# A change to a kernel

A Trainium2 kernel in raw Bass. Each change is traced through the code before it is run; then its result is given, and at the end why.

## The inputs

From the reference program:

~~~python
D_MODEL = 2048
BATCH = 1
SEQ = 256
DEPTH = 2
HEAD_DIM = 128
N_HEADS_A = D_MODEL // HEAD_DIM
N_KV_A = 4
ROT_DIM = HEAD_DIM // 4
IDX_HEADS = 16
IDX_DIM = 64
IDX_ROT = IDX_DIM // 4
TOPK_MAX = 256
N_HEADS_B = D_MODEL // HEAD_DIM
N_KV_B = 4
BLOCK_Q = 128
PLE_DIM = 256
ROPE_THETA = 500000.0
LN_EPS = 1e-5
N_A_LAYERS = DEPTH // 2
N_B_LAYERS = DEPTH - N_A_LAYERS
ALPHA = (2.0 * DEPTH) ** 0.25
BETA = (8.0 * DEPTH) ** -0.25
WIDTH_A = N_HEADS_A * HEAD_DIM
KVW_A = N_KV_A * HEAD_DIM
SPLITS_A = tuple(int(c) for c in np.cumsum([WIDTH_A, KVW_A, KVW_A, WIDTH_A, IDX_HEADS * IDX_DIM, IDX_DIM]))
COLS_A = WIDTH_A + 2 * KVW_A + WIDTH_A + IDX_HEADS * IDX_DIM + IDX_DIM + IDX_HEADS
WIDTH_B = N_HEADS_B * HEAD_DIM
KVW_B = N_KV_B * HEAD_DIM
DEPTH_2 = 1
MIX_WIDTH = D_MODEL
MLA_WIDTH = D_MODEL // 2
HGRN_WIDTH = MIX_WIDTH - MLA_WIDTH
MLA_HEADS = 8
MLA_V_DIM = MLA_WIDTH // MLA_HEADS
MLA_NOPE_DIM = 128
MLA_ROPE_DIM = 64
MLA_Q_RANK = D_MODEL // 4
N_MOD = 6
def setup_inputs(seed=0):
    out = dict(first_inputs(seed))
    for name, value in second_inputs(seed + 1).items():
        if name != "x":
            out[name + "_2"] = value
    return out
def setup_inputs(seed=0):
    import zlib
    import numpy as np
    out = dict(_drawn_inputs(seed))
    spreads = {}
    factors = {'b_mod_2': 3.718,
     'post_mix_g_2': 4.153,
     'pre_mlp_g_2': 4.052,
     'post_mlp_g_2': 4.531,
     'q_norm_g_2': 8.0,
     'kv_norm_g_2': 8.0,
     'hgrn_norm_g_2': 18.612,
     'hgrn_lb_logits_fwd_2': 4.75,
     'hgrn_lb_logits_bwd_2': 4.359}
    for name, (base, spread) in spreads.items():
        noise = np.random.default_rng([zlib.crc32(name.encode()), seed]).standard_normal(out[name].shape)
        drawn = base * np.exp(spread * noise) if base else spread * noise
        out[name] = __import__('jax').numpy.asarray(drawn.astype(out[name].dtype))
    for name, factor in factors.items():
        out[name] = (out[name] * factor).astype(out[name].dtype)
    return out
~~~

## The kernel

This version passes the check below. Parts that the changes do not touch are left out, as marked.

~~~python
from collections import defaultdict, namedtuple
from contextlib import ExitStack
import concourse.bass as bass
from concourse import mybir
F32 = mybir.dt.float32
F32R = mybir.dt.float32r
I32 = mybir.dt.int32
U8 = mybir.dt.uint8
ACT = mybir.ActivationFunctionType
ALU = mybir.AluOpType
AXX = mybir.AxisListType.X
P = 128
RB = 2
# ... lines 14 to 16 left out
HD = 128
NH = 16
NKV = 4
GROUP = NH // NKV
# ... lines 21 to 30 left out
HH = 8
LEVELS = 8
WORDS = 24704
RING = 3
# ... lines 35 to 67 left out
    for n, (name, units, mods, kq, width) in enumerate(STAGES):
# ... lines 69 to 82 left out
PLAN = plan()
def raw_plan():
    at, slots, counts, before = 0, [], [], []
    last, n = [-1] * 4, [0] * 4
    for st in PLAN.values():
        places = range(3 if st.name in THREE_RAW else 4)
        for _ in range(4 * st.units + sum(st.mods)):
# ... lines 90 to 96 left out
    return slots, counts, before, sorted((last[k], k) for k in range(4))
RAW_SLOT, RAW_COUNT, RAW_BEFORE, RAW_LAST = raw_plan()
def quarter_at(st, u, j):
    return st.q0[u] + j + LEAD[st.mods[u]][j]
# ... lines 101 to 107 left out
class Lane:
# ... lines 109 to 111 left out
    def at(self, key="step"):
        return self.base.get(key, 0) + self.n[key]
    def did(self, ins):
        ins.then_inc(self.step, 1)
        self.n["step"] += 1
    def sync(self):
        self.eng.wait_ge(self.step, self.at())
    def link(self, ins):
        self.did(ins)
        self.sync()
    def loop(self, count, per, body, first=0):
# ... lines 123 to 153 left out
def crossed(x, half, flip=False):
    (plane, _), d = x.ap[1], 0
# ... lines 156 to 158 left out
def build(nc, d, out):
    ctx = ExitStack()
    with ctx:
# ... lines 162 to 164 left out
        def _(eng):
            sync_program(nc, eng, m, d, out)
        @block.gpsimd
        def _(eng):
            pool_program(nc, eng, m, d)
        @block.scalar
        def _(eng):
            scalar_program(nc, eng, m, d)
        @block.vector
        def _(eng):
            vector_program(nc, eng, m, d)
        @block.tensor
        def _(eng):
            tensor_program(nc, eng, m, d)
def memory(nc, ctx, d, out):
# ... lines 180 to 184 left out
    def sem(name):
        return ctx.enter_context(nc.semaphore(name))
    arena = nc.alloc_sbuf_tensor("arena", [P, WORDS], F32)
    base = nc.lookup_mloc(arena).addr
    def at(name, word, shape, dt=F32):
# ... lines 190 to 195 left out
    raw_arena = nc.alloc_sbuf_tensor("raw", [P, 4, 2048], F32)
    raw_base = nc.lookup_mloc(raw_arena).addr
    m.raw = raw_arena
# ... lines 199 to 204 left out
    m.hi, m.lo = sb("w_high", [P, RING, 2048], F32R), sb("w_low", [P, RING, 2048], F32R)
    m.xh, m.xl = sb("x_high", [P, KT, T], F32R), sb("x_low", [P, KT, T], F32R)
# ... lines 207 to 216 left out
    m.st = sb("stats", [P, RB, 4, 6])
    m.mv = sb("mean_var", [P, 2 * RB, 2])
    m.rstd = sb("rstd", [P, 2 * RB])
    m.msq = sb("mean_square", [P, 2 * RB])
    m.x_sq = sb("x_square_sums", [P, RB, 4])
    m.dummy = sb("credit_word", [P, 1])
    m.res = at("residual", 0, [P, RB, D])
# ... lines 224 to 228 left out
    m.x0t = at("x_t", 0, [P, KT, T])
    m.pa = at("proj_a", 4096, [P, RB, 6224])
# ... lines 231 to 244 left out
    m.a_rs = at("a_inverse_sum", 3904, [P, NKV, RB, GROUP])
# ... lines 246 to 250 left out
    m.pb = at("proj_b", 4096, [P, RB, 5120])
# ... lines 252 to 290 left out
    m.a_og = at("a_out_gated", 1792, [P, 2, RB, GROUP * HD])
    m.b_sp = [at(f"b_softplus_{c}", w, [P, 2, GROUP * HD]) for c, w in enumerate((19712, 21248, 18176, 14336))]
    m.b_sp2 = [at(f"b_softplus_late_{c}", w, [P, GROUP * HD]) for c, w in enumerate((20736, 22272, 19200, 17408))]
    m.b_og = at("b_out_gated", 20736, [P, 2, RB, GROUP * HD])
# ... lines 295 to 298 left out
    m.mix = at("mix", 4096, [P, RB, D])
# ... lines 300 to 305 left out
    m.ur = at("u_rows", 16384, [P, 2, RB, 512])
    m.z_pg = at_raw("z_row_post", 2048 * RAW_LAST[0][1], [P, D])
# ... lines 308 to 314 stand in the diff
    m.s_raw_used = sem("raw_used")
    m.s_w_high = sem("w_high")
    m.s_w_used = sem("w_used")
    m.s_x_high_ready = sem("x_high_ready")
    m.s_x_low_ready = sem("x_low_ready")
    m.s_y_ready = sem("y_ready")
# ... lines 321 to 326 stand in the diff
    m.s_rows2_landed = sem("rows2_landed")
    m.s_gain_rows_landed = sem("gain_rows_landed")
# ... lines 329 to 331 left out
    m.s_out_stored = sem("out_stored")
# ... lines 333 to 343 left out
    m.s_first_rows = sem("first_rows_whole")
# ... lines 345 to 351 left out
    m.s_mlp_done = sem("mlp_done")
# ... lines 353 to 389 left out
    m.s_b_ogr = sem("b_ogr")
# ... lines 391 to 447 left out
    m.s_g_free = [sem(f"product_free_{b}") for b in range(2)]
# ... lines 449 to 451 left out
ROWS_TWO = ((0, 0), (0, 1), (1, 0), (1, 1), (0, 2), (1, 2), (0, 3), (1, 3))
ROWS_THREE = ((0, 0), (0, 1), (0, 2), (1, 0), (1, 1), (1, 2), (0, 3), (1, 3))
# ... lines 454 to 472 left out
def sync_program(nc, sp, m, d, out):
    lane = Lane(sp, m.s_pe_step)
    def load_quarter(st, u, j, src):
        at = quarter_at(st, u, j)
# ... lines 477 to 479 left out
        sp.dma_start(m.raw[:, k, 0:st.kq * st.width], src).then_inc(m.s_landed[k], 16)
    def load_tile(at, src):
        sp.wait_ge(m.s_raw_used, RAW_BEFORE[at] + 5)
        k = RAW_SLOT[at]
        sp.dma_start(m.raw[:, k, :], src).then_inc(m.s_landed[k], 16)
    def load_unit(name, u, after=()):
        st = PLAN[name]
# ... lines 487 to 493 left out
    def gemm(name, before_tail=None, next_too=True, after=()):
        st = PLAN[name]
        def turn(i):
            load_unit(name, 2 * i + 1, after)
            load_unit(name, 2 * i + 2, after)
# ... lines 499 to 504 left out
        gemm_turns(st, turn, tail)
    def bring(tile, src, s):
# ... lines 507 to 513 stand in the diff
        bring(m.posi[:, 0:RB], d.positions.rearrange("o (r p) -> p (o r)", p=P), m.s_pos_landed)
        bring(m.posi[:, RB:2 * RB], d.positions_2.rearrange("o (r p) -> p (o r)", p=P), m.s_pos_landed)
    bring(m.rot[:], d.rates, m.s_pos_landed)
    bring(m.cond[:], rows(d.c, D), m.s_cond_landed)
    bring(m.const[:], d.consts, m.s_const_landed)
# ... lines 519 to 526 left out
    def x_rows_in():
        sp.wait_ge(m.s_a_done, NKV)
        bring(m.res[:], d.x.rearrange(tokens, p=P), m.s_x_landed)
    def norm_rows(layer):
        def gain():
            if layer:
                sp.wait_ge(m.s_b_done, NKV)
# ... lines 534 to 555 left out
    bring(m.res_d.rearrange(tokens, p=P), m.res[:], m.s_res_stored)
    def unit_by_unit(name):
        for u in range(1 if name == "c_f" else 0, PLAN[name].units):
            load_unit(name, u)
            if name == "c_f" and u in (1, 2):
                sp.wait_ge(m.s_w_used, 4 * PLAN["c_f"].g0 + 8)
# ... lines 562 to 566 left out
    sp.wait_ge(m.s_m_pmt, 3)
    unit_by_unit("c_oh")
    sp.wait_ge(m.s_h_am, 2 * HH)
    bring(m.cond[:], rows(d.c, D), m.s_cond_landed)
    unit_by_unit("c_om")
    def x_rows():
        sp.wait_ge(m.s_m_done, MH + 2)
        sp.wait_ge(m.s_mod_stored, 48)
        bring(m.x_pg[:], rows(m.mod_d[2 * D:3 * D], D), m.s_gain_rows_landed)
        bring(m.x_g1[:], rows(m.mod_d[4 * D:5 * D], D), m.s_gain_rows_landed)
        sp.wait_ge(m.s_res_stored, 16)
        bring(m.res[:], m.res_d.rearrange(tokens, p=P), m.s_res2_landed)
        bring(m.x_sh[:], rows(m.mod_d[3 * D:4 * D], D), m.s_rows2_landed)
    x_rows()
    mlp = PLAN["mlp"]
    for u in range(mlp.units):
        load_unit("mlp", u)
# ... lines 584 to 593 stand in the diff
               (m.s_m_done, 2), (m.s_ple_free, 1)]
    credits += [(s, 1) for s in m.s_g_free + m.s_t_free]
    for n, (s, k) in enumerate(credits):
# ... lines 597 to 600 left out
    nc.gpsimd.tensor_copy(m.a_ikd[:, :, 0, :], m.pa[:, :, 6144:6208]).then_inc(m.s_a_k_t, 1)
    nc.gpsimd.tensor_copy(m.a_ikd[:, :, 1, :], m.pa[:, :, 6144:6208]).then_inc(m.s_a_k_t, 1)
# ... lines 603 to 605 left out
def scalar_program(nc, act, m, d):
    lane = Lane(act, m.s_act_step)
    def high(st, u, js=range(4), aside=None):
        n = st.kq * st.width
        for j in js:
            at = quarter_at(st, u, j)
            act.wait_ge(m.s_landed[RAW_SLOT[at]], 16 * RAW_COUNT[at])
            act.wait_ge(m.s_w_used, 4 * (st.g0 + u) + j + 5 - RING)
            act.activation(m.hi[:, slot(st, u, j), 0:n], m.raw[:, RAW_SLOT[at], 0:n], ACT.Copy).then_inc(m.s_w_high, 1)
            if aside:
                aside(j)
    def high_unit(name, u, js=range(4), aside=None):
        high(PLAN[name], u, js, aside)
    def product(st, i, k):
        act.wait_ge(m.s_w_used, 4 * (st.g0 + 2 * i + k) + 8)
# ... lines 621 to 629 left out
    def gemm(name, take, next_too=True, late=0, aside=None):
        st = PLAN[name]
        def by(u):
            return aside and (lambda j: aside(4 * u + j + 4 - RING))
        def turn(i):
            high_unit(name, 2 * i + 1, range(3), by(2 * i))
            take(st, i, 0)
            high_unit(name, 2 * i + 1, [3], by(2 * i))
            high_unit(name, 2 * i + 2, range(3), by(2 * i + 1))
            take(st, i, 1)
            high_unit(name, 2 * i + 2, [3], by(2 * i + 1))
# ... lines 641 to 653 left out
    def keep(tile, col, func=ACT.Copy):
        def take(st, i, k):
            src = product(st, i, k)
            act.activation(tile[:, :, bass.ds(col + st.width * (2 * i + k), st.width)], src, func).then_inc(m.s_g_free[k], 1)
# ... lines 658 to 660 left out
    def high_columns(k0, uses):
        for q in range(uses):
            n = lane.n["T"]
            act.wait_ge(m.s_t_full[n % 2], n // 2 + 1)
            act.activation(m.xh[:, k0 + 2 * q:k0 + 2 * q + 2, :], m.t[:, n % 2, :].rearrange("p (k t) -> p k t", k=2), ACT.Copy)\
               .then_inc(m.s_x_high_ready, 1)
            lane.n["T"] += 1
    def head_columns(k0, uses):
        for q in range(uses):
            n = lane.n["T"]
            act.wait_ge(m.s_t_full[n % 2], n // 2 + 1)
            act.activation(m.xh[:, k0 + 2 * q:k0 + 2 * q + 2, :], m.t[:, n % 2, :].rearrange("p (k t) -> p k t", k=2), ACT.Identity, scale=m.h_ng[:])\
               .then_inc(m.s_x_high_ready, 1)
            lane.n["T"] += 1
    def std(first=0, last=RB):
        lane.n["var"] += 1
        act.wait_ge(m.s_var_ready, lane.n["var"])
        act.activation(m.rstd[:, first:last], m.msq[:, first:last], ACT.Sqrt).then_inc(m.s_std_ready, 1)
    def row_high(items, some):
        for i in some:
            rb, c = items[i]
            n = lane.n["T"]
            act.wait_ge(m.s_t_full[n % 2], n // 2 + 1)
# ... lines 684 to 690 stand in the diff
    mod_bias(0, MODS_FIRST)
    act.wait_ge(m.s_cond_landed, 16)
    act.activation(m.cond[:], m.cond[:], ACT.Silu).then_inc(m.s_cond_ready, 1)
# ... lines 694 to 698 left out
    def index_aside(b):
        if b == KEYS_AT:
            act.wait_ge(m.s_a_ktp, 1)
            act.activation(m.a_ikt[:], m.u[:, 1, 0:T], ACT.Copy).then_inc(m.s_a_k_copied, 1)
        t = b - DOTS_AT
        if 0 <= t < IDX_PAIRS:
            if t >= 2:
                act.wait_ge(m.s_a_idx_done, t - 1)
            for hh, bank in enumerate((m.t[:, 1, 0:384], m.u[:, 1, 0:384])):
                act.wait_ge(m.s_a_dots, t + 1)
                act.activation(m.a_rl[:, t % 2, hh], bank, ACT.Relu, scale=IDX_D ** -0.5 * IDX_H ** -0.5).then_inc(m.s_a_relu, 1)
        t = b - DOTS_AT + 1
        if 0 <= t < IDX_PAIRS:
            act.wait_ge(m.s_a_iqt, t + 1)
            act.activation(m.a_iqt[:, t % 2], m.t[:, 0, 0:T], ACT.Copy).then_inc(m.s_a_iqc, 1)
    gemm("a_qkv", keep(m.pa, 0), aside=index_aside)
    def exps(c):
        act.wait_ge(m.s_a_nmax, c + 1)
        lg0, lg1 = logits(m, c)
        for hh in range(GROUP):
            for rb, x in enumerate((lg0[:, hh], lg1[:, hh])):
                act.activation(x, x, ACT.Exp, bias=m.a_nm[:, c, rb, hh:hh + 1], accum_out=m.a_sum[:, c, rb, hh:hh + 1]).then_inc(m.s_a_p, 1)
    def a_scores_aside(b):
        if b == A_KEYS_AT:
            act.wait_ge(m.s_a_ktp, 2)
            act.activation(m.a_kt[:].rearrange("p (a k) t -> p a (k t)", a=2), m.t[:], ACT.Copy).then_inc(m.s_a_k_copied, 1)
        t = b - A_DOTS_AT
        if 0 <= t < PAIRS:
            act.wait_ge(m.s_a_z, t + 1)
            for hh, bank in enumerate((m.t[:, 1], m.u[:, 1])):
                h = HD * (2 * t + hh)
                act.activation(m.pa[:, 0, h:h + HD], bank[:, 0:HD], ACT.Copy, scale=HD ** -0.5).then_inc(m.s_a_zc, 1)
                act.activation(m.a_l1[:, 2 * t + hh], bank[:, HD:3 * HD], ACT.Copy, scale=HD ** -0.5).then_inc(m.s_a_zc, 1)
        t = b - A_DOTS_AT + 1
        if 0 <= t < PAIRS:
            act.wait_ge(m.s_a_qtp, t + 1)
            act.activation(m.a_qt[:, t % 2], m.t[:, 0, :], ACT.Copy).then_inc(m.s_a_qtc, 1)
        if b >= A_DOTS_AT + 4 and (b - A_DOTS_AT) % 2 == 0 and b < A_DOTS_AT + 10:
            exps((b - A_DOTS_AT) // 2 - 2)
    gemm("a_gate", keep(m.pa, 3072, ACT.Silu), late=2, aside=a_scores_aside)
    def head_high(bank, h):
# ... lines 740 to 746 stand in the diff
            act.wait_ge(m.s_a_ptp, i + 1)
            if c >= 2:
                act.wait_ge(m.s_a_o, c - 1)
            act.activation(m.a_pt[c % 2][:, n], m.g[:, i % 4, :], ACT.Copy).then_inc(m.s_a_ptc, 1)
# ... lines 751 to 761 left out
    def norm_and_embed(name_out, name_ple, layer):
        gemm(name_out, nothing, late=3)
        rows_in(name_ple)
        def gate(st, i, k):
            if (layer, 2 * i + k) == (1, 3):
                act.wait_ge(m.s_first_rows, 3)
# ... lines 768 to 772 left out
    def rows_in(name, between=None):
# ... lines 774 to 846 left out
        st = PLAN["ple1"]
# ... lines 848 to 910 left out
    def by_rows(name, first, tile, func, col, slots, ahead):
        st, done = PLAN[name], first
# ... lines 913 to 931 left out
        st = PLAN[name]
# ... lines 933 to 951 left out
    for q, bank in enumerate((m.u[:, 0], m.u[:, 1], m.g[:, 3])):
# ... lines 953 to 1008 left out
    for b in range(8):
        u, j = divmod(b, 4)
        for rb in range(RB):
            mla_slot(2 * b + rb)
        if b % 2:
            k = (b // 2) % 2
            act.wait_ge(m.s_w_used, 4 * (oh.g0 + u) + 4 + j + 1)
            act.activation(m.mix[:, :, 512 * (b // 2):512 * (b // 2) + 512], m.g[:, 2 * k:2 * k + 2, :], ACT.Copy).then_inc(m.s_g_free[k], 1)
        st, v = (oh, b + 3) if b + 3 < 8 else (om, b - 5)
# ... lines 1018 to 1030 left out
    def whole(rb):
        std(rb, rb + 1)
        for c in range(4):
            act.wait_ge(m.s_x_added, 4 * rb + c + 1)
            act.activation(m.mix[:, rb, 512 * c:512 * c + 512], m.res[:, rb, 512 * c:512 * c + 512], ACT.Square, accum_out=m.x_sq[:, rb, c:c + 1]).then_inc(m.s_x_sq, 1)
        std(rb, rb + 1)
# ... lines 1037 to 1044 stand in the diff
    row_high(ROWS_THREE, [5, 6, 7])
    mlp = PLAN["mlp"]
    def mlp_high(q, k, js=range(4)):
        high(mlp, 8 * q + k, js)
    def squares(q, k):
        act.wait_ge(m.s_w_used, 4 * (mlp.g0 + 8 * q + k) + 8)
# ... lines 1051 to 1053 left out
    def u_high(q, k):
        for half in range(2):
            b = (mlp_t0 + half) % 2
            act.wait_ge(m.s_t_full[b], (mlp_t0 + half) // 2 + 4 * q + k + 1)
            act.activation(m.uh[:, 4 * k + 2 * half:4 * k + 2 * half + 2, :], m.t[:, b, :].rearrange("p (k t) -> p k t", k=2), ACT.Copy)\
               .then_inc(m.s_x_high_ready, 1)
    mlp_t0 = lane.n["T"]
    def quarter(q, last):
        for k in range(8):
            if k == 4:
                mlp_high(q, 5, [0])
                u_high(q, 3)
                mlp_high(q, 5, [1, 2])
            elif k < 7 or not last:
                mlp_high(q, k + 1, range(3))
            if k < 4:
                squares(q, k)
            if last and k == 4:
                mod_store(3, MODS_MIXER, MODS_LAST)
            if 1 <= k <= 3:
                u_high(q, k - 1)
            if k < 7 or not last:
# ... lines 1076 to 1082 stand in the diff
    def low(st, u, js=range(4), aside=None):
        n = st.kq * st.width
        for j in js:
            at = quarter_at(st, u, j)
            dve.wait_ge(m.s_w_high, 4 * (st.g0 + u) + j + 1)
            r = slot(st, u, j)
            dve.tensor_tensor(m.lo[:, r, 0:n], m.raw[:, RAW_SLOT[at], 0:n], m.hi[:, r, 0:n].bitcast(F32), ALU.subtract).then_inc(m.s_raw_used, 1)
# ... lines 1090 to 1094 left out
    def low_unit(name, u, js=range(4), aside=None):
        low(PLAN[name], u, js, aside)
    def mod_tile(tile, at):
        dve.wait_ge(m.s_landed[RAW_SLOT[at]], 16 * RAW_COUNT[at])
        w = m.raw[:, RAW_SLOT[at], :]
        stt(w, w, 1.0, m.cond[:], ALU.mult, ALU.mult, accum_out=m.modc[:, tile:tile + 1]).then_inc(m.s_raw_used, 1)
# ... lines 1101 to 1111 left out
    def gemm(name, take=None, next_too=True, late=0, aside=None):
        st = PLAN[name]
# ... lines 1114 to 1118 left out
        def turn(i):
            low_unit(name, 2 * i + 1, range(3), by(2 * i))
            after(i, 0)
            low_unit(name, 2 * i + 1, [3], by(2 * i))
            low_unit(name, 2 * i + 2, range(3), by(2 * i + 1))
            after(i, 1)
            low_unit(name, 2 * i + 2, [3], by(2 * i + 1))
# ... lines 1126 to 1154 left out
        st = PLAN[name]
# ... lines 1156 to 1158 left out
    def rope(x, heads, half, rates, rb, tmp, out=None):
# ... lines 1160 to 1162 left out
        by = [tmp[:, c, 0:heads * 2 * half].rearrange("p (h a e) -> p h a e", h=heads, a=2) for c in range(2)]
# ... lines 1164 to 1168 left out
    def inverse_std(first=0, last=RB):
        lane.n["std"] += 1
        dve.wait_ge(m.s_std_ready, lane.n["std"])
        lane.link(dve.reciprocal(m.rstd[:, first:last], m.rstd[:, first:last]))
    def row_low(items, i):
        rb, c = items[i]
        n = lane.n["T"]
        dve.wait_ge(m.s_x_high_ready, lane.n["xh"] + 1)
        k, t = slice(4 * c, 4 * c + 4), slice(P * rb, P * rb + P)
        dve.tensor_tensor(m.xl[:, k, t], m.t[:, n % 2, :].rearrange("p (k t) -> p k t", k=4), m.xh[:, k, t].bitcast(F32), ALU.subtract)\
           .then_inc(m.s_t_free[n % 2], 1)
        lane.n["T"] += 1
        lane.n["xh"] += 1
    def spread(n_chunks):
        for rb in range(RB):
            lane.did(dve.bn_aggr(m.mv[:, rb, :], m.st[:, rb, 0:n_chunks, :]))
        lane.sync()
    def mean_square():
        mean, var = m.mv[:, 0:RB, 0], m.mv[:, 0:RB, 1]
        lane.link(dve.tensor_tensor(m.msq[:, 0:RB], mean, mean, ALU.mult))
        stt(m.msq[:, 0:RB], m.msq[:, 0:RB], RMS_EPS, var, ALU.add, ALU.add).then_inc(m.s_var_ready, 1)
    def row_mean_square(rb):
        mean, var = m.mv[:, rb, 0:1], m.mv[:, rb, 1:2]
        lane.link(dve.tensor_tensor(m.msq[:, rb:rb + 1], mean, mean, ALU.mult))
        stt(m.msq[:, rb:rb + 1], m.msq[:, rb:rb + 1], RMS_EPS, var, ALU.add, ALU.add).then_inc(m.s_var_ready, 1)
    def chunk(c):
        return slice(512 * c, 512 * c + 512)
    def rows_in(normalise, following, whole):
# ... lines 1197 to 1214 left out
        row_low(ROWS_TWO, 7)
    def arriving(normalise, following):
        for c in range(4):
            normalise(c)
            if c in (0, 3):
# ... lines 1220 to 1226 stand in the diff
        lane.n["xh"] += 1
        low_unit("a_idx", 0, [c])
    dve.wait_ge(m.s_pos_landed, 48)
    lane.link(dve.tensor_copy(m.posf[:], m.posi[:]))
    na = ROT_A + ROT_I
    for rb in range(RB):
# ... lines 1233 to 1241 left out
    dve.tensor_scalar(m.turns[:], m.turns[:], -1.0, 1.5707963267948966, ALU.mult, ALU.add).then_inc(m.s_angles_ready, 1)
# ... lines 1243 to 1246 left out
    for rb in range(RB):
# ... lines 1248 to 1281 left out
    for rb in range(RB):
# ... lines 1283 to 1288 left out
        for lg, first, last in ((lg0, 0, P), (lg1, P, 384)):
# ... lines 1290 to 1296 left out
    gemm("a_gate", late=2, aside=a_scores_aside)
    def head_low(bank, h):
        xl, xh = (x[:, bass.ds(h, 1), :].rearrange("p k t -> p (k t)") for x in (m.xl, m.xh))
        return dve.tensor_tensor(xl, m.t[:, bank, T:2 * T], xh.bitcast(F32), ALU.subtract)
# ... lines 1301 to 1307 stand in the diff
        dve.wait_ge(m.s_a_o, c + 1)
# ... lines 1309 to 1315 stand in the diff
    products_kept("a_gate")
    a_gated(0)
    a_gated(1)
    group_low(0, m.s_a_xh, m.s_a_done)
    low_unit("a_out", 0, [2])
# ... lines 1321 to 1326 left out
    def norm_and_embed(name_out, name_ple, layer):
        def add(st, i, k):
# ... lines 1329 to 1334 left out
            stt(m.res[:, :, chunk(u)], m.res[:, :, chunk(u)], ALPHA, m.g[:, 2 * k:2 * k + 2, :], ALU.mult, ALU.add).then_inc(m.s_g_free[k], 1)
# ... lines 1336 to 1338 left out
        gemm(name_out, add, late=3)
# ... lines 1340 to 1350 left out
        def whole(rb):
            x = m.res[:, rb, chunk(3)]
            if rb == 0:
                dve.wait_ge(m.s_first_rows, 1 + layer)
                lane.link(stt(x, x, ALPHA, m.g[:, 2, :], ALU.mult, ALU.add))
            else:
                product_done(st_out, 1, 1)
                stt(x, x, ALPHA, m.g[:, 3, :], ALU.mult, ALU.add).then_inc(m.s_g_free[1], 1)
                dve.wait_ge(m.s_g_free[1], st_out.s0 // 2 + 3)
            lane.link(dve.bn_stats(m.st[:, rb, 3, :], x))
            lane.link(dve.bn_aggr(m.mv[:, rb, :], m.st[:, rb, 0:4, :]))
            dve.tensor_scalar(m.msq[:, rb:rb + 1], m.mv[:, rb, 1:2], LN_EPS, None, ALU.add).then_inc(m.s_var_ready, 1)
            if rb == 0:
                dve.wait_ge(m.s_rows_landed, 32 * (layer + 1))
            centred(rb, 0)
            inverse_std(rb, rb + 1)
            shifted(rb, 0)
# ... lines 1368 to 1405 left out
    def magnitudes(c):
        for out, z in zip((m.b_sp[c], m.b_sp2[c]), scores(m, c)):
            stt(out[:], z, -1.0, z, ALU.mult, ALU.min).then_inc(m.s_b_abs, 1)
    def softplus(c):
        dve.wait_ge(m.s_b_l, 2 * c + 2)
        for out, z in zip((m.b_sp[c], m.b_sp2[c]), scores(m, c)):
            stt(out[:], z, 0.0, out[:], ALU.max, ALU.add).then_inc(m.s_b_spr, 1)
    def less_later(c):
        z01, z2 = scores(m, c)
        for n, z in enumerate((z2, z01[:, 0], z01[:, 1])):
            dve.wait_ge(m.s_b_sfx, 3 * c + n + 1)
            dve.tensor_tensor(z, z, m.g[:, (3 * c + n) % 4, :], ALU.subtract).then_inc(m.s_b_a1, 1)
# ... lines 1418 to 1424 stand in the diff
            magnitudes((b - 5) // 2)
        if b == 9:
# ... lines 1427 to 1527 left out
    def decayed(h, group):
        dve.wait_ge(m.s_h_ex, 4 * h + 2 * group + 2)
        for l in range(4):
            half = P >> (4 * group + l)
# ... lines 1532 to 1542 left out
    def heads_slot(n):
# ... lines 1544 to 1555 left out
        if p >= 0 and s == 3:
            banks = m.u if p == HH - 1 else m.t
# ... lines 1558 to 1611 left out
    for q, bank in enumerate((m.u[:, 0], m.u[:, 1], m.g[:, 3])):
# ... lines 1613 to 1635 left out
    for rb in range(RB):
# ... lines 1637 to 1654 left out
    for rb in range(RB):
# ... lines 1656 to 1699 left out
    def add_row(b, rb):
# ... lines 1701 to 1705 left out
        else:
            dve.wait_ge(m.s_w_used, 4 * om.g0 + 4 + b + 1)
            dve.tensor_tensor(x, x, m.g[:, 2 * k + 1, :], ALU.add).then_inc(m.s_g_free[k], 1)
            dve.wait_ge(m.s_g_free[k], (om.s0 + b) // 2 + 2)
# ... lines 1710 to 1713 left out
    for k in range(2):
        dve.wait_ge(m.s_g_free[k], om.s0 // 2 + 1)
# ... lines 1716 to 1729 left out
    def mix_gain(c):
        x = m.mix[:, :, chunk(c)]
        lane.did(dve.tensor_tensor(x, x, m.x_pg[:, chunk(c)].unsqueeze(1).broadcast_to((P, RB, 512)), ALU.mult))
# ... lines 1733 to 1745 stand in the diff
    def second(rb):
        dve.wait_ge(m.s_x_sq, 4 * rb + 4)
        lane.link(dve.tensor_reduce(m.msq[:, rb:rb + 1], m.x_sq[:, rb, :], AXX, ALU.add))
        dve.tensor_scalar(m.msq[:, rb:rb + 1], m.msq[:, rb:rb + 1], 1.0 / D, RMS_EPS, ALU.mult, ALU.add).then_inc(m.s_var_ready, 1)
        inverse_std(rb, rb + 1)
    def mlp_normed(rb, c):
        o = m.mix[:, rb, chunk(c)]
        lane.link(stt(o, m.res[:, rb, chunk(c)], m.rstd[:, rb:rb + 1], m.x_g1[:, chunk(c)], ALU.mult, ALU.mult))
        dve.tensor_tensor(o, o, m.x_sh[:, chunk(c)], ALU.add).then_inc(m.s_y_ready, 1)
# ... lines 1755 to 1757 left out
    mix_gain(0)
    add_row(6, 0)
    mix_gain(1)
# ... lines 1761 to 1779 stand in the diff
    mlp_normed(1, 1)
    row_low(ROWS_THREE, 3)
    mlp_normed(1, 2)
    row_low(ROWS_THREE, 4)
# ... lines 1784 to 1789 left out
    mlp = PLAN["mlp"]
    dve.wait_ge(m.s_cond_ready, 2)
    t0, x0 = lane.n["T"], lane.n["xh"]
    def hidden_low(q, k):
        for half in range(2):
            b = (t0 + half) % 2
            dve.wait_ge(m.s_x_high_ready, x0 + 8 * q + 2 * k + half + 1)
# ... lines 1797 to 1799 left out
    def hidden_quarter(q, last):
        for k in range(8):
# ... lines 1802 to 1811 left out
            if k < 7 or not last:
                low(mlp, 8 * q + k + 1, [3])
            if k >= 4:
                if last and k == 7:
                    dve.wait_ge(m.s_rows2_landed, 64)
# ... lines 1817 to 1822 stand in the diff
                ins = dve.tensor_tensor(y, y, products, ALU.add) if q else dve.tensor_copy(y, products)
                ins.then_inc(m.s_g_free[k % 2], 1)
                if last:
                    dve.wait_ge(m.s_g_free[k % 2], mlp.s0 // 2 + 4 * q + k // 2 + 2)
                    for rb in range(RB):
                        lane.did(dve.bn_stats(m.st[:, rb, k - 4, :], m.y[:, rb, chunk(k - 4)]))
    def gain_chunk(c):
        y = m.y[:, :, chunk(c)]
# ... lines 1831 to 1850 stand in the diff
                a, w = slice(P * rb, P * rb + P), (slot(st, u, j), slice(st.width * kk, st.width * kk + st.width))
                bank = m.g[:, 2 * pair + rb, 0:st.width]
                parts = ((xh, m.hi), (xh, m.lo), (xl, m.hi))
                for n, (x, wt) in enumerate(parts):
# ... lines 1855 to 1866 stand in the diff
    def unit(st, u, half_s, pair, xh=m.xh, xl=m.xl, aside=None):
        pe.wait_ge(m.s_g_free[pair], half_s + 1)
        for j in range(4):
            quarter(st, u, j, pair, 4 * j, j == 0, j == 3, xh, xl)
# ... lines 1871 to 1888 stand in the diff
        def pair(i, first=None):
            for k in range(2):
# ... lines 1891 to 1921 left out
    def arriving(x, y_total, per_chunk):
        def go(st):
            n, y = lane.n["T"], lane.n["y"]
            pe.wait_ge(m.s_g_free[0], st.s0 // 2 + 1)
# ... lines 1926 to 1931 left out
            for c in range(4):
                for b in range(2):
                    pe.wait_ge(m.s_t_free[b], (n + 2 * c + 2 + 1 - b) // 2 + 1)
# ... lines 1935 to 1941 stand in the diff
            pe.wait_ge(m.s_y_ready, y + i + 1)
            b = bank_for_columns()
            for kt in range(4):
                ins = pe.transpose(m.t[:, b, P * kt:P * kt + P], x[:, rb, 512 * c + P * kt:512 * c + P * kt + P], m.ident)
            ins.then_inc(m.s_t_full[b], 1)
        def begin():
            nonlocal n, y
            n, y = lane.n["T"], lane.n["y"]
            turn(0)
# ... lines 1951 to 1961 stand in the diff
        return begin, go
    def columns_split():
# ... lines 1964 to 1966 left out
    def pieces(dst, src, n, sem):
        for a in range(n):
            ins = pe.transpose(dst(a), src(a), m.ident)
# ... lines 1970 to 1978 stand in the diff
        for kv in range(NKV):
            for rb in range(RB):
                c = T * (kv % 2) + P * rb
                ins = pe.transpose(banks[:, kv // 2, c:c + P], src[:, rb, col0 + HD * kv:col0 + HD * kv + HD], m.ident)
# ... lines 1983 to 2031 left out
    def probs_transposed(c):
        pe.wait_ge(m.s_a_p, 2 * GROUP * (c + 1))
        lg0, lg1 = logits(m, c)
        for n, (lg, first) in enumerate(((lg0, 0), (lg1, 0), (lg1, P))):
            i = 3 * c + n
            if i < 4:
                pe.wait_ge(m.s_g_free[i // 2], (gate.s0 + gate.units) // 2 + 1)
            else:
                pe.wait_ge(m.s_a_ptc, i - 3)
# ... lines 2041 to 2049 stand in the diff
            pe.matmul(banks[:, 1, h], probs[1][:, h], v[0], start=True, stop=False)
            ins = pe.matmul(banks[:, 1, h], probs[2][:, h], v[1], start=False, stop=True)
# ... lines 2052 to 2058 stand in the diff
        attend_group(c, [m.a_pt[c % 2][:, n] for n in range(3)], v, (m.s_a_ptc, 3 * c + 3), m.s_a_done, m.s_a_o)
    def a_columns(c):
        group_columns(c, m.a_og, m.s_a_ogr, m.s_a_ogt)
# ... lines 2062 to 2072 left out
    def groups_arriving(done, last_columns):
        def go(st):
            for j in range(4):
                pe.wait_ge(done, j + 1)
# ... lines 2077 to 2080 left out
    def norm_and_embed(name_out, name_ple, layer, first, last=None):
        begin, go = rows_arriving(m.res, ROWS_TWO)
# ... lines 2083 to 2129 left out
        first, second = m.b_sp[c], m.b_sp2[c]
# ... lines 2131 to 2158 left out
    begin, go = rows_arriving(m.c_h, ROWS_TWO)
# ... lines 2160 to 2252 left out
        st = PLAN[name]
# ... lines 2254 to 2270 left out
    for q, bank in enumerate((m.u[:, 0], m.u[:, 1], m.g[:, 3])):
# ... lines 2272 to 2276 left out
    for rb in range(RB):
# ... lines 2278 to 2286 left out
    for st, x0 in ((uq, 0), (ukv, 4)):
# ... lines 2288 to 2348 left out
    for b in range(8):
        u, j = divmod(b, 4)
        k = (b // 2) % 2
        if b % 2 == 0:
            pe.wait_ge(m.s_g_free[k], (oh.s0 + b // 2) // 2 + 1)
        pe.wait_ge(m.s_raw_used, quarter_at(oh, u, j) + 5)
        for rb in range(RB):
            ins = half(oh, u, j, m.g[:, 2 * k + rb], rb, 8 + 4 * (b % 2), b % 2 == 0, b % 2 == 1)
            if rb:
                ins.then_inc(m.s_w_used, 1)
            mla_slot(2 * b + rb)
    rest = list(range(16, MLA_FIRST_SLOT + 2 * MH + 4))
    for b in range(6):
        u, j = divmod(b, 4)
        k = j % 2
        pe.wait_ge(m.s_g_free[k], (om.s0 + b) // 2 + 1)
        if j == 0:
            pe.wait_ge(m.s_m_done, 4 + 4 * u + 2)
        pe.wait_ge(m.s_raw_used, quarter_at(om, u, j) + 5)
        for rb in range(RB):
            ins = half(om, u, j, m.g[:, 2 * k + rb], rb, 4 * u, True, True)
            if rb:
                ins.then_inc(m.s_w_used, 1)
            if rest:
                mla_slot(rest.pop(0))
    for rb in range(RB):
        for j in range(2, 4):
            pe.wait_ge(m.s_g_free[j % 2], (om.s0 + 4 + j) // 2 + 1)
# ... lines 2377 to 2383 stand in the diff
        for half in range(2):
            b = (t0 + half) % 2
            pe.wait_ge(m.s_t_free[b], (t0 + half) // 2 + 4 * q + k + 1)
            blocks(b, lambda kt, rb: m.ur[:, k % 2, rb, T * half + P * kt:T * half + P * kt + P])
    def hidden_quarter(q, first=None, last=False):
        for k in range(8):
            xs = (m.xh, m.xl) if k < 4 else (m.uh, m.ul)
            if first and k == 0:
                first(mlp)
            elif k == 4:
                pe.wait_ge(m.s_g_free[0], mlp.s0 // 2 + 4 * q + 3)
                for j in range(4):
                    if j == 2:
                        hidden_columns(q, 3)
# ... lines 2398 to 2403 stand in the diff
                hidden_columns(q, k - 1)
            if last and k == 3:
# ... lines 2406 to 2408 left out
def shape_constants():
# ... lines 2410 to 2421 left out
    def level(l):
        half = P >> l
# ... lines 2424 to 2426 left out
    for n, pair in enumerate(order):
# ... lines 2428 to 2433 left out
def packed(inputs):
# ... lines 2435 to 2438 left out
    def pieces(w, width):
        k = w.reshape(w.shape[0] // P, P, 4, width).transpose(2, 1, 0, 3)
        return k.reshape(1, 4, P, -1)
# ... lines 2442 to 2475 left out
    d.x_t, d.p_t = a["x_t"], a["p_t"]
# ... lines 2477 to 2510 left out
~~~

## The check

Each version is built for the chip and then run in the instruction-level simulator with its race detector on. The run must end, and the outputs must be finite and agree with the reference within bounds. A version can fail by a data race, a semaphore race, a deadlock, NaN or inf, wrong values, a read of memory that it has not written, or a refusal by the build. The simulator fills memory that was never written with NaN and refuses most reads of bytes that still belong to an earlier tile.

## Change 1, to the kernel above

~~~diff
--- before.py
+++ after.py
@@ -308,7 +308,7 @@
     m.g = ps("products", [P, 4, 512])
     m.t = ps("transposed", [P, 2, 512])
     m.u = ps("aside", [P, 2, 512])
-    m.pairs = [m.u, m.t]
+    m.pairs = [m.u, m.t, m.u, m.g[:, 2:4, :]]
     m.mod_d = nc.dram_tensor("mod_row", (6 * D,), F32).ap()
     m.res_d = nc.dram_tensor("residual_kept", (T, D), F32).ap()
     m.s_landed = [sem(f"quarter_landed_{j}") for j in range(4)]
@@ -321,6 +321,8 @@
     m.s_const_landed = sem("const_landed")
     m.s_cond_landed = sem("cond_landed")
     m.s_xt_landed = [sem(f"x_t_landed_{c}") for c in range(4)]
+    m.s_first_x = sem("first_x_landed")
+    m.s_first_w = sem("first_weights_landed")
     m.s_x_landed = sem("x_landed")
     m.s_pos_landed = sem("pos_landed")
     m.s_rows_landed = sem("rows_landed")
@@ -507,7 +509,12 @@
         sp.dma_start(tile, src).then_inc(s, 16)
     tokens = "(r p) n -> p r n"
     a_idx = PLAN["a_idx"]
-    for j in range(4):
+    h = 2 * a_idx.width
+    bring(m.x0t[:, 0:2, :], d.x_t[:, 0:2, :], m.s_first_x)
+    bring(m.raw[:, RAW_SLOT[0], 0:h], d.w["a_idx"][0, 0][:, 0:h], m.s_first_w)
+    bring(m.x0t[:, 2:4, :], d.x_t[:, 2:4, :], m.s_xt_landed[0])
+    bring(m.raw[:, RAW_SLOT[0], h:2 * h], d.w["a_idx"][0, 0][:, h:2 * h], m.s_landed[RAW_SLOT[0]])
+    for j in range(1, 4):
         bring(m.x0t[:, 4 * j:4 * j + 4, :], d.x_t[:, 4 * j:4 * j + 4, :], m.s_xt_landed[j])
         load_quarter(a_idx, 0, j, d.w["a_idx"][0, j])
     with nc.allow_non_contiguous_dma(reason="512 positions"):
@@ -584,10 +591,11 @@
     sp.wait_ge(m.s_raw_used, RAW_LAST[0][0] + 5)
     sp.wait_ge(m.s_mod_stored, 64)
     bring(m.z_pg[:], rows(m.mod_d[5 * D:6 * D], D), m.s_rows2_landed)
-    for c in range(4):
-        sp.wait_ge(m.s_mlp_done, RB * c + RB)
-        bring(out.rearrange(tokens, p=P)[:, :, 512 * c:512 * c + 512], m.res[:, :, 512 * c:512 * c + 512], m.s_out_stored)
-    sp.wait_ge(m.s_out_stored, 64)
+    for rb in range(RB):
+        for c in range(4):
+            sp.wait_ge(m.s_mlp_done, 4 * rb + c + 1)
+            bring(out.rearrange(tokens, p=P)[:, rb, 512 * c:512 * c + 512], m.res[:, rb, 512 * c:512 * c + 512], m.s_out_stored)
+    sp.wait_ge(m.s_out_stored, 16 * 4 * RB)
 def pool_program(nc, pool, m, d):
     lane = Lane(pool, m.s_pool_step)
     credits = [(m.s_raw_used, 4), (m.s_w_used, 4), (m.s_mod_stored, 16),
@@ -684,7 +692,17 @@
             act.activation(m.xh[:, 4 * c:4 * c + 4, P * rb:P * rb + P], m.t[:, n % 2, :].rearrange("p (k t) -> p k t", k=4), ACT.Copy)\
                .then_inc(m.s_x_high_ready, 1)
             lane.n["T"] += 1
-    for c in range(4):
+    h = 2 * PLAN["a_idx"].width
+    act.wait_ge(m.s_first_x, 16)
+    act.activation(m.xh[:, 0:2, :], m.x0t[:, 0:2, :], ACT.Copy).then_inc(m.s_first_x, 1)
+    act.wait_ge(m.s_first_w, 16)
+    act.wait_ge(m.s_w_used, 5 - RING)
+    act.activation(m.hi[:, 0, 0:h], m.raw[:, RAW_SLOT[0], 0:h], ACT.Copy).then_inc(m.s_first_w, 1)
+    act.wait_ge(m.s_xt_landed[0], 16)
+    act.activation(m.xh[:, 2:4, :], m.x0t[:, 2:4, :], ACT.Copy).then_inc(m.s_x_high_ready, 1)
+    act.wait_ge(m.s_landed[RAW_SLOT[0]], 16)
+    act.activation(m.hi[:, 0, h:2 * h], m.raw[:, RAW_SLOT[0], h:2 * h], ACT.Copy).then_inc(m.s_w_high, 1)
+    for c in range(1, 4):
         act.wait_ge(m.s_xt_landed[c], 16)
         act.activation(m.xh[:, 4 * c:4 * c + 4, :], m.x0t[:, 4 * c:4 * c + 4, :], ACT.Copy).then_inc(m.s_x_high_ready, 1)
         high_unit("a_idx", 0, [c])
@@ -740,7 +758,7 @@
         return act.activation(m.xh[:, bass.ds(h, 1), :].rearrange("p k t -> p (k t)"), m.t[:, bank, T:2 * T], ACT.Copy)
     def group_high(c, transposed, done):
         act.wait_ge(transposed, c + 1)
-        act.activation(m.xh[:, GROUP * c:GROUP * c + GROUP, :].rearrange("p (a k) t -> p a (k t)", a=2), m.pairs[c % 2][:], ACT.Copy).then_inc(done, 1)
+        act.activation(m.xh[:, GROUP * c:GROUP * c + GROUP, :].rearrange("p (a k) t -> p a (k t)", a=2), m.pairs[c][:, :, :], ACT.Copy).then_inc(done, 1)
     def probs_copied(c):
         for n in range(3):
             i = 3 * c + n
@@ -1037,8 +1055,8 @@
     whole(0)
     high_unit("mlp", 0, [1])
     row_high(ROWS_THREE, [0, 1])
+    high_unit("mlp", 0, [2])
     row_high(ROWS_THREE, [2])
-    high_unit("mlp", 0, [2])
     whole(1)
     row_high(ROWS_THREE, [3, 4])
     high_unit("mlp", 0, [3])
@@ -1076,7 +1094,8 @@
                 mlp_high(q, k + 1, [3])
     for q in range(4):
         quarter(q, q == 3)
-    std()
+    for rb in range(RB):
+        std(rb, rb + 1)
 def vector_program(nc, dve, m, d):
     lane = Lane(dve, m.s_dve_step)
     stt = dve.scalar_tensor_tensor
@@ -1220,7 +1239,17 @@
                 low_unit(following, 0, [3 if c else 2])
             low_columns(4 * c, 2)
     dve.memset(m.grow[:], 1.0).then_inc(m.s_gain_ones, 1)
-    for c in range(4):
+    h = 2 * PLAN["a_idx"].width
+    dve.wait_ge(m.s_first_x, 17)
+    dve.tensor_tensor(m.xl[:, 0:2, :], m.x0t[:, 0:2, :], m.xh[:, 0:2, :].bitcast(F32), ALU.subtract).then_inc(m.s_first_x, 1)
+    dve.wait_ge(m.s_first_w, 17)
+    dve.tensor_tensor(m.lo[:, 0, 0:h], m.raw[:, RAW_SLOT[0], 0:h], m.hi[:, 0, 0:h].bitcast(F32), ALU.subtract).then_inc(m.s_first_w, 1)
+    dve.wait_ge(m.s_x_high_ready, 1)
+    dve.tensor_tensor(m.xl[:, 2:4, :], m.x0t[:, 2:4, :], m.xh[:, 2:4, :].bitcast(F32), ALU.subtract).then_inc(m.s_x_low_ready, 1)
+    lane.n["xh"] += 1
+    dve.wait_ge(m.s_w_high, 1)
+    dve.tensor_tensor(m.lo[:, 0, h:2 * h], m.raw[:, RAW_SLOT[0], h:2 * h], m.hi[:, 0, h:2 * h].bitcast(F32), ALU.subtract).then_inc(m.s_raw_used, 1)
+    for c in range(1, 4):
         k = slice(4 * c, 4 * c + 4)
         dve.wait_ge(m.s_x_high_ready, c + 1)
         dve.tensor_tensor(m.xl[:, k, :], m.x0t[:, k, :], m.xh[:, k, :].bitcast(F32), ALU.subtract).then_inc(m.s_x_low_ready, 1)
@@ -1301,7 +1330,7 @@
     def group_low(c, high_ready, done):
         dve.wait_ge(high_ready, c + 1)
         xl, xh = (x[:, GROUP * c:GROUP * c + GROUP, :].rearrange("p (a k) t -> p a (k t)", a=2) for x in (m.xl, m.xh))
-        dve.tensor_tensor(xl, m.pairs[c % 2][:], xh.bitcast(F32), ALU.subtract).then_inc(done, 1)
+        dve.tensor_tensor(xl, m.pairs[c][:, :, :], xh.bitcast(F32), ALU.subtract).then_inc(done, 1)
     def a_gated(c):
         dve.wait_ge(m.s_a_p, 2 * GROUP * (c + 1))
         lane.link(dve.reciprocal(m.a_rs[:, c], m.a_sum[:, c]))
@@ -1309,7 +1338,7 @@
         for hh in range(GROUP):
             h, g = slice(HD * hh, HD * hh + HD), 3072 + HD * (GROUP * c + hh)
             for rb in range(RB):
-                ins = stt(m.a_og[:, c % 2, rb, h], m.pairs[c % 2][:, rb, h], m.a_rs[:, c, rb, hh:hh + 1], m.pa[:, rb, g:g + HD], ALU.mult, ALU.mult)
+                ins = stt(m.a_og[:, c % 2, rb, h], m.pairs[c][:, rb, h], m.a_rs[:, c, rb, hh:hh + 1], m.pa[:, rb, g:g + HD], ALU.mult, ALU.mult)
                 if (hh, rb) != (GROUP - 1, RB - 1):
                     lane.did(ins)
         ins.then_inc(m.s_a_ogr, 1)
@@ -1418,7 +1447,7 @@
     def gate_group(c):
         dve.wait_ge(m.s_b_o, c + 1)
         g = 3072 + GROUP * HD * c
-        dve.tensor_tensor(m.b_og[:, c % 2], m.pairs[c % 2][:], m.pb[:, :, g:g + GROUP * HD], ALU.mult).then_inc(m.s_b_ogr, 1)
+        dve.tensor_tensor(m.b_og[:, c % 2], m.pairs[c][:, :, :], m.pb[:, :, g:g + GROUP * HD], ALU.mult).then_inc(m.s_b_ogr, 1)
     def softplus_aside(b):
         if b in (5, 7):
             masked((b - 5) // 2)
@@ -1733,13 +1762,15 @@
     def mix_gain_row(rb, c):
         x = m.mix[:, rb, chunk(c)]
         lane.did(dve.tensor_tensor(x, x, m.x_pg[:, chunk(c)], ALU.mult))
-    def whole(rb):
+    def whole(rb, between=None):
         lane.sync()
         lane.link(dve.bn_aggr(m.mv[:, rb, :], m.st[:, rb, 0:4, :]))
         row_mean_square(rb)
         for c in (2, 3):
             mix_gain_row(rb, c)
         inverse_std(rb, rb + 1)
+        if between:
+            between()
         for c in range(4):
             x = m.res[:, rb, chunk(c)]
             stt(x, m.mix[:, rb, chunk(c)], m.rstd[:, rb:rb + 1], x, ALU.mult, ALU.add).then_inc(m.s_x_added, 1)
@@ -1761,19 +1792,18 @@
     add_row(7, 0)
     dve.wait_ge(m.s_res2_landed, 16)
     whole(0)
-    low_unit("mlp", 0, [0])
     add_row(6, 1)
     second(0)
     dve.wait_ge(m.s_rows2_landed, 48)
     mlp_normed(0, 0)
+    low_unit("mlp", 0, [0])
+    row_low(ROWS_THREE, 0)
     mlp_normed(0, 1)
-    row_low(ROWS_THREE, 0)
     low_unit("mlp", 0, [1])
     row_low(ROWS_THREE, 1)
     mlp_normed(0, 2)
     add_row(7, 1)
-    row_low(ROWS_THREE, 2)
-    whole(1)
+    whole(1, lambda: row_low(ROWS_THREE, 2))
     low_unit("mlp", 0, [2])
     second(1)
     mlp_normed(1, 0)
@@ -1817,6 +1847,7 @@
                     lane.sync()
                     for c in range(3):
                         gain_chunk(c)
+                    return
                 dve.wait_ge(m.s_w_used, 4 * (mlp.g0 + 8 * q + k) + 8)
                 y = m.y[:, :, chunk(k - 4)]
                 products = m.g[:, 2 * (k % 2):2 * (k % 2) + 2, :]
@@ -1831,20 +1862,29 @@
         lane.did(dve.tensor_tensor(y, y, m.z_pg[:, chunk(c)].unsqueeze(1).broadcast_to((P, RB, 512)), ALU.mult))
     for q in range(4):
         hidden_quarter(q, q == 3)
-    lane.sync()
-    spread(4)
-    mean_square()
-    gain_chunk(3)
-    inverse_std()
-    for c in range(4):
-        for rb in range(RB):
+    for rb in range(RB):
+        y = m.y[:, rb, chunk(3)]
+        if rb == 0:
+            dve.wait_ge(m.s_first_rows, 4)
+        else:
+            dve.wait_ge(m.s_w_used, 4 * (mlp.g0 + mlp.units) + 4)
+        lane.link(dve.tensor_tensor(y, y, m.g[:, 2 + rb, :], ALU.add))
+        lane.link(dve.bn_stats(m.st[:, rb, 3, :], y))
+        lane.link(dve.bn_aggr(m.mv[:, rb, :], m.st[:, rb, 0:4, :]))
+        row_mean_square(rb)
+        lane.did(dve.tensor_tensor(y, y, m.z_pg[:, chunk(3)], ALU.mult))
+        inverse_std(rb, rb + 1)
+        for c in range(4):
             x = m.res[:, rb, chunk(c)]
             stt(x, m.y[:, rb, chunk(c)], m.rstd[:, rb:rb + 1], x, ALU.mult, ALU.add).then_inc(m.s_mlp_done, 1)
 def tensor_program(nc, pe, m, d):
     lane = Lane(pe, m.s_pe_step)
-    def quarter(st, u, j, pair, x0, first, last, xh=m.xh, xl=m.xl, middle=None):
-        pe.wait_ge(m.s_raw_used, quarter_at(st, u, j) + 5)
+    def quarter(st, u, j, pair, x0, first, last, xh=m.xh, xl=m.xl, middle=None, whole=True):
+        if whole:
+            pe.wait_ge(m.s_raw_used, quarter_at(st, u, j) + 5)
         for kk in range(st.kq):
+            if not whole and kk == st.kq // 2:
+                pe.wait_ge(m.s_raw_used, quarter_at(st, u, j) + 5)
             if middle and kk == st.kq // 2:
                 middle()
             for rb in range(RB):
@@ -1855,12 +1895,12 @@
                     ins = pe.matmul(bank, x[:, x0 + kk, a], wt[(slice(None),) + w],
                                     start=first and kk == 0 and n == 0, stop=last and kk == st.kq - 1 and n == 2)
         ins.then_inc(m.s_w_used, 1)
-    def half(st, u, j, bank, rb, x0, first, last, middle=None, at=1):
+    def half(st, u, j, bank, rb, x0, first, last, middle=None, at=1, xh=m.xh, xl=m.xl):
         for kk in range(st.kq):
             if middle and kk == at:
                 middle()
             w = (slot(st, u, j), slice(st.width * kk, st.width * kk + st.width))
-            for n, (x, wt) in enumerate(((m.xh, m.hi), (m.xh, m.lo), (m.xl, m.hi))):
+            for n, (x, wt) in enumerate(((xh, m.hi), (xh, m.lo), (xl, m.hi))):
                 ins = pe.matmul(bank[:, 0:st.width], x[:, x0 + kk, P * rb:P * rb + P], wt[(slice(None),) + w],
                                 start=first and kk == 0 and n == 0, stop=last and kk == st.kq - 1 and n == 2)
         return ins
@@ -1871,18 +1911,18 @@
             if aside:
                 aside(j)
     def row_by_row(begin):
-        def last(st, u, half_s, pair, aside):
+        def last(st, u, half_s, pair, aside, xh=m.xh, xl=m.xl):
             pe.wait_ge(m.s_g_free[pair], half_s + 1)
             for j in range(2):
-                quarter(st, u, j, pair, 4 * j, j == 0, False)
+                quarter(st, u, j, pair, 4 * j, j == 0, False, xh, xl)
             for j in range(2, 4):
                 pe.wait_ge(m.s_raw_used, quarter_at(st, u, j) + 5)
-                ins = half(st, u, j, m.g[:, 2 * pair], 0, 4 * j, False, j == 3)
+                ins = half(st, u, j, m.g[:, 2 * pair], 0, 4 * j, False, j == 3, xh=xh, xl=xl)
                 if aside:
                     aside(j)
             ins.then_inc(m.s_first_rows, 1)
-            half(st, u, 2, m.g[:, 2 * pair + 1], 1, 8, False, False).then_inc(m.s_w_used, 1)
-            half(st, u, 3, m.g[:, 2 * pair + 1], 1, 12, False, True, begin).then_inc(m.s_w_used, 1)
+            half(st, u, 2, m.g[:, 2 * pair + 1], 1, 8, False, False, xh=xh, xl=xl).then_inc(m.s_w_used, 1)
+            half(st, u, 3, m.g[:, 2 * pair + 1], 1, 12, False, True, begin, xh=xh, xl=xl).then_inc(m.s_w_used, 1)
         return last
     def gemm(name, after=None, first=None, aside=None, last=None):
         st = PLAN[name]
@@ -1935,7 +1975,7 @@
                 quarter(st, 0, c, 0, 4 * c, c == 0, c == 3, middle=(lambda: arrive(c + 1)) if c < 3 else None)
             lane.n["y"] += y_total
         return go
-    def rows_arriving(x, items):
+    def rows_arriving(x, items, kept_rows=False):
         n, y = None, None
         def turn(i):
             rb, c = items[i]
@@ -1951,11 +1991,14 @@
         def go(st):
             if n is None:
                 begin()
-            pe.wait_ge(m.s_g_free[0], st.s0 // 2 + 1)
+            if not kept_rows:
+                pe.wait_ge(m.s_g_free[0], st.s0 // 2 + 1)
             for i, (rb, c) in enumerate(items):
+                if kept_rows and (rb, c) == (1, 0):
+                    pe.wait_ge(m.s_g_free[0], st.s0 // 2 + 1)
                 pe.wait_ge(m.s_t_free[(n + i) % 2], (n + i) // 2 + 2)
                 pe.wait_ge(m.s_raw_used, quarter_at(st, 0, c) + 5)
-                ins = half(st, 0, c, m.g[:, rb], rb, 4 * c, c == 0, c == 3, (lambda: turn(i + 1)) if i + 1 < len(items) else None, 1 if i < 2 else 2)
+                ins = half(st, 0, c, m.g[:, rb], rb, 4 * c, c == 0, c == 3, (lambda: turn(i + 1)) if i + 1 < len(items) else None, (1, 3)[i] if i < 2 else 2)
                 if (1 - rb, c) in items[:i]:
                     ins.then_inc(m.s_w_used, 1)
             lane.n["y"] += len(items)
@@ -1970,9 +2013,12 @@
         ins.then_inc(sem, 1)
     def first_columns(st):
         pe.wait_ge(m.s_g_free[0], st.s0 // 2 + 1)
+        pe.wait_ge(m.s_first_x, 18)
+        pe.wait_ge(m.s_first_w, 18)
         for j in range(4):
-            pe.wait_ge(m.s_x_low_ready, j + 1)
-            quarter(st, 0, j, 0, 4 * j, j == 0, j == 3)
+            if j:
+                pe.wait_ge(m.s_x_low_ready, j + 1)
+            quarter(st, 0, j, 0, 4 * j, j == 0, j == 3, middle=None if j else (lambda: pe.wait_ge(m.s_x_low_ready, 1)), whole=j > 0)
     gemm("a_idx", None, first_columns)
     pe.wait_ge(m.s_const_landed, 16)
     def keys(src, col0, banks):
@@ -2041,9 +2087,9 @@
             pieces(lambda hh: m.g[:, i % 4, P * hh:P * hh + P], lambda hh: lg[:, hh, first:first + P], GROUP, m.s_a_ptp)
     def attend_group(c, probs, v, ready, split, done):
         pe.wait_ge(*ready)
-        if c >= 2:
-            pe.wait_ge(split, c - 1)
-        banks = m.pairs[c % 2]
+        if c == 2:
+            pe.wait_ge(split, 1)
+        banks = m.pairs[c]
         for hh in range(GROUP):
             h = slice(HD * hh, HD * hh + HD)
             pe.matmul(banks[:, 0, h], probs[0][:, h], v[0], start=True, stop=True)
@@ -2052,7 +2098,7 @@
         ins.then_inc(done, 1)
     def group_columns(c, og, gated, transposed):
         pe.wait_ge(gated, c + 1)
-        pieces(lambda a: m.pairs[c % 2][:, a // 4, P * (a % 4):P * (a % 4) + P],
+        pieces(lambda a: m.pairs[c][:, a // 4, P * (a % 4):P * (a % 4) + P],
                lambda a: og[:, c % 2, a % 2, HD * (a // 2):HD * (a // 2) + HD], 2 * GROUP, transposed)
     def a_attend(c):
         v = [m.pa[:, s, 2560 + HD * c:2560 + HD * c + HD] for s in range(RB)]
@@ -2377,7 +2423,7 @@
             pe.wait_ge(m.s_raw_used, quarter_at(om, 1, j) + 5)
             half(om, 1, j, m.g[:, 2 * (j % 2) + rb], rb, 4, True, True).then_inc(m.s_w_used if rb else m.s_om_rows, 1)
     mlp = PLAN["mlp"]
-    _, first = rows_arriving(m.mix, ROWS_THREE)
+    _, first = rows_arriving(m.mix, ROWS_THREE, True)
     t0 = lane.n["T"] + 8
     def hidden_columns(q, k):
         pe.wait_ge(m.s_g_free[k % 2], mlp.s0 // 2 + 4 * q + k // 2 + 2)
@@ -2398,6 +2444,8 @@
                     for half in range(2):
                         pe.wait_ge(m.s_t_free[(t0 + half) % 2], (t0 + half) // 2 + 4 * q + j + 2)
                     quarter(mlp, 8 * q + 4, j, 0, 4 * j, j == 0, j == 3, m.uh, m.ul)
+            elif last and k == 7:
+                row_by_row(None)(mlp, 8 * q + k, mlp.s0 // 2 + 4 * q + k // 2, k % 2, None, *xs)
             else:
                 unit(mlp, 8 * q + k, mlp.s0 // 2 + 4 * q + k // 2, k % 2, *xs)
             if 1 <= k <= 3:
~~~

### Trace

1. The diff, in order.
- `m.pairs` becomes u, t, u, g banks 2–3.
- Two semaphores, `s_first_x` and `s_first_w`, are new.
- Sync: the first x and weight quarter is brought in as two halves.
- Sync: the output goes out per row block and chunk, 8 stores.
- Scalar: halves of quarter 0; `group_high` indexes `pairs[c]`; `high_unit("mlp", 0, [2])` goes ahead of `row_high` 2; two final `std` calls.
- Vector: halves of quarter 0; `pairs[c]` in four helpers; `whole(rb, between)`; the MLP start is reordered; the tail is done row by row.
- Tensor: `whole` in `quarter`; xh/xl in `half` and `row_by_row`; `kept_rows`; transpose point `(1, 3)[i]`; `first_columns`; `attend_group` waits only at c == 2; the last MLP unit goes row by row.

2. First quarter, counts. `s_first_x` gets 16 (DMA), 1 (ACT, after wait 16), 1 (DVE, after wait 17); PE waits 18. `s_first_w` is the same. Each threshold has one chain that can meet it, and the Trainium skill's DMA page says the full 16 means all data landed. `s_landed[RAW_SLOT[0]]` still receives one 16, from the second half, so later `RAW_COUNT` waits are unchanged.

3. First quarter, data. PE for kk 0, 1 reads xh, xl at k 0–1 and hi, lo columns 0:h with h two widths; 18 covers all four. At kk = 2 it waits `quarter_at + 5` on `s_raw_used`, then `middle` waits `s_x_low_ready` 1. DVE's second lo increments `s_raw_used` once and its second xl increments `s_x_low_ready` once, so j = 1..3 still wait j + 1 = 2..4. `lane.n["xh"]` rises by one in place of the loop's c = 0. ACT's `s_w_used` wait is 5 - 3 = 2, under the pool's credit of 4. Could slot 0 be refilled before the first-half lo read ends? The refill waits on the second lo, later on the same vector queue, which the skill's PSUM page calls strict FIFO. Closed.

4. Group 3 in g banks 2 and 3, layer A. `probs_transposed` uses bank i % 4; for c = 3, i = 9, 10, 11 take banks 1, 2, 3. Does the attend overwrite probabilities not yet copied? It waits `(m.s_a_ptc, 3 * c + 3)` = 12, every copy. c = 0, 1, 2 use u, t, u; c = 2 waits split 1, which is `group_low(0)`, after `group_high(0)` read u. c = 3 shares no bank with an earlier group, so its old split wait is not needed.

5. When is pair 1 next written? `a_out` unit 0 writes banks 0–1, and `groups_arriving` waits `done` up to 4 before its last quarter. `s_a_done` 4 is `group_low(3)`, after ACT's read. Unit 1, which writes banks 2–3, follows on PE. Closed. The slice `m.g[:, 2:4, :]` is [P, 2, 512], as u and t are, and the helpers index it in three dimensions.

6. Layer B: suffixes sit in g bank (3c + n) % 4, again 1, 2, 3 for c = 3. `less_later` reads them to make z, from which the probabilities come, so an attend on c = 3 has these reads behind it provided its ready wait follows z. That wait is left out; the data flow requires it, since the probabilities are its operands.

7. `kept_rows`: PE now starts MLP row 0 in bank 0 without `s_g_free[0]`. Is `add_row(6, 0)` finished reading bank 0? Item 0 needs `turn(0)`, which waits `s_y_ready`, from `mlp_normed(0, 0)`, issued after `add_row(6, 0)`, `add_row(7, 0)`, `whole(0)` on DVE. Bank 1 still holds om's row 1; at (1, 0) the wait `st.s0 // 2 + 1` comes back, met by `add_row(6, 1)`. Banks 0 and 1 are separate, so PE writing 0 while DVE reads 1 is no collision, and the start flag clears only bank 0.

8. Deadlock in the reordered MLP start. DVE: normed(0,0), low 0, row_low 0, normed(0,1), low 1, row_low 1, normed(0,2), add_row(7,1), whole(1) with row_low 2 inside, low 2. ACT: whole(0), high 1, row_high 0, 1, high 2, row_high 2, whole(1).
- row_low 0 needs turn 0 (y 1) and row_high 0; high 1 before it needs only om quarters and landed weights.
- turn 1 sits in item 0, after row_low 0 and low 0, with y 2 following row_low 0.
- turn 2 sits in item 1 at kk = 3, after row_low 1 and low 1, with y 3.
- DVE then waits in `inverse_std` for ACT's first std of `whole(1)`, behind high 2 and row_high 2. High 2 needs the last om quarter used; row_high 2 needs turn 2. Neither needs DVE past `row_mean_square`.
- row_low 2 follows, then low 2 opens item 2, whose turn 3 needs normed(1,0) after `second(1)`; ACT's squares need only `s_x_added`.
No cycle.

9. The transpose point 3 for i = 1 also serves other stages. Their quarters address x at 4 * c with four blocks, so kk reaches 3. No wait within that half depends on the later turn.

10. Last MLP unit: q = 3, k = 7, u = 31, pair 1. `last` waits `half_s + 1` as `unit` does; `s_w_used` gets 2 from quarters and 2 from row 1's halves, total 4. `s_first_rows`: vector waits 1 and 2 for the two layers and scalar waits 3 for the second embedding, so this is the fourth; the tail waits 4. `begin` None means `middle` is skipped. xh/xl are uh/ul. High j = 3 needs only j = 0 used, so the interleaving does not starve.

11. Vector tail. At k = 7 the function returns after `gain_chunk` 0–2. Row 0 adds bank 2 while PE fills bank 3. Row 1 waits `4 * (g0 + 32) + 4`, equal to the old `4 * (g0 + 31) + 8`. Is the q = 2 write of y chunk 3 ordered? PE's `s_g_free[1]` wait precedes `s_first_rows` 4, so it is. Every link waits the whole step count, covering earlier `bn_stats` and gains; `inverse_std` links after chunk 3's gain, before y is read.

12. ACT's two stds match two `s_var_ready` increments. Stores wait 4rb + c + 1 = 1..8, the DVE order, and the end waits 128 = 8 × 16. Each store's chunk is not written again.

13. No fault stands. The riskiest access is PE writing bank 0 early for MLP row 0; `s_y_ready` from `mlp_normed(0, 0)` closes it. The remaining doubt is the unprinted layer-B ready wait. The forecast is a pass.

Verdict before the run: it passes the check (chance of passing: 82 in 100).

### Result

The version passed the check. It also gave the right result on a Trainium2 chip.

## Why change 1 passed

A near version failed with a semaphore race:

~~~text
SemaphoreRace: DVE (I-3250) increments semaphore 104:raw_used from 4 to 5 and is not ordered after Pool (I-1128)'s wait for it >= 1, which can be met by Pool (I-1127) (incremented it to 4) and also by this update: on hardware the wait may pass after either.
~~~

From that version to this one:

~~~diff
--- before.py
+++ after.py
@@ -697,4 +697,5 @@
     act.activation(m.xh[:, 0:2, :], m.x0t[:, 0:2, :], ACT.Copy).then_inc(m.s_first_x, 1)
     act.wait_ge(m.s_first_w, 16)
+    act.wait_ge(m.s_w_used, 5 - RING)
     act.activation(m.hi[:, 0, 0:h], m.raw[:, RAW_SLOT[0], 0:h], ACT.Copy).then_inc(m.s_first_w, 1)
     act.wait_ge(m.s_xt_landed[0], 16)
~~~

The place most easily broken was the rewritten first quarter: it no longer goes through `high`, whose `act.wait_ge(m.s_w_used, 4 * (st.g0 + u) + j + 5 - RING)` stood before the first weight cast. The change restates it as `act.wait_ge(m.s_w_used, 5 - RING)`, that is, at least 2. The near version lacked only that line.

Its message names the pair. Pool I-1127 raised `raw_used` to 4 and I-1128 waits for at least 1; DVE I-3250 raises it from 4 to 5, unordered after that wait, which either update could meet, and, since it races, unordered after the counted increment too.

In the passing version the order is a chain. `credits` lists `(m.s_raw_used, 4)` before `(m.s_w_used, 4)`. The loop body is left out; from the message, likely each credit is followed by its wait. So `s_w_used` reaches 2 only after Pool has passed its `raw_used` wait. ACT waits for that, casts and raises `s_first_w` to 17. DVE waits for 17, and its `s_raw_used` increment comes later on its queue. Without the line, ACT's start hangs on landed DMAs alone, and nothing printed links DVE to Pool's wait or to the increment that it counted.

The early write of bank 0 for MLP row 0 holds through `s_y_ready`, as traced.

The trace in hindsight. Step 1 miscounts: on Vector the diff brings `pairs[c]` into three helpers, `group_low`, `a_gated` and `gate_group`, not four; nothing later rests on that count. Step 13 decided the forecast by collecting the closed checks, and steps 7 and 8 closed the largest reordering with correct counts. Step 3 met the deciding line, "ACT's `s_w_used` wait is 5 - 3 = 2, under the pool's credit of 4", but used it as a threshold that can be met. It did not see that the wait orders DVE's `s_raw_used` increment after Pool's own wait, so the near version's risk was never asked about. Step 6 rested on the unprinted layer-B ready wait, and step 10's "fourth" on producers partly left out; the pass in simulator and chip run showed no failure from either. Step 5's pairing of `a_out` units with banks also leans on lines left out.

To carry over. When a first-use path is unrolled out of a helper, check that each wait of the helper is restated, and ask what it orders besides its buffer: here a slot-reuse wait already met by the start-up credit also kept a later increment behind the credit engine's own wait.
